# A change to a kernel

A Trainium2 kernel in Tile. Each change is traced through the code before it is run; then its result is given, and at the end why.

## The inputs

From the reference program:

~~~python
D_MODEL = 1024
BATCH = 1
SEQ = 512
DEPTH = 1
GRID_W = 64
N_HEADS = 16
HEAD_DIM = D_MODEL // N_HEADS
ATTN_WIDTH = N_HEADS * HEAD_DIM
WIN_ROWS = 8
WIN_COLS = 16
Q_COLS = 16
K_COLS = 32
N_CBLK = GRID_W // Q_COLS
LRU_WIDTH = D_MODEL
LRU_BLOCKS = 16
LRU_BLOCK = LRU_WIDTH // LRU_BLOCKS
LRU_C = 8.0
CONV_W = 4
CONV_LEFT = 2
D_FF = 2816
FFN_RES = 0.5
EPS = 1e-6
IN_WIDTH = 2 * LRU_WIDTH + 3 * ATTN_WIDTH + 2 * D_MODEL
kernel_name = 'hybrid_rglru_natten_macaron_block'
_drawn_inputs = setup_inputs
def setup_inputs(seed: int = 0) -> dict:
    key = jax.random.key(seed)
    ks = jax.random.split(key, 20)
    f32 = jnp.float32
    nrm = lambda k, shape, s: jax.random.normal(k, shape, f32) * s
    u = jax.random.uniform(ks[10], (DEPTH, 2, LRU_WIDTH), f32, minval=0.9, maxval=0.999)
    sg = u ** (1.0 / LRU_C)
    lru_lambda = jnp.log(sg) - jnp.log1p(-sg)
    return {
        'x': jax.random.normal(ks[0], (BATCH, SEQ, D_MODEL), f32),
        'norm_ffn1': 1.0 + nrm(ks[1], (DEPTH, D_MODEL), 0.02),
        'w_ffn1_gu': nrm(ks[2], (DEPTH, D_MODEL, 2 * D_FF), D_MODEL ** -0.5),
        'w_ffn1_down': nrm(ks[3], (DEPTH, D_FF, D_MODEL), D_FF ** -0.5),
        'norm_mix': 1.0 + nrm(ks[4], (DEPTH, D_MODEL), 0.02),
        'w_in': nrm(ks[5], (DEPTH, D_MODEL, IN_WIDTH), D_MODEL ** -0.5),
        'conv_w': nrm(ks[6], (DEPTH, CONV_W, LRU_WIDTH), CONV_W ** -0.5),
        'conv_b': nrm(ks[7], (DEPTH, LRU_WIDTH), 0.01),
        'lru_w_gates': nrm(ks[8], (DEPTH, 2, 2, LRU_BLOCKS, LRU_BLOCK, LRU_BLOCK), LRU_BLOCK ** -0.5),
        'lru_b_gates': nrm(ks[9], (DEPTH, 2, 2, LRU_WIDTH), 0.1),
        'lru_lambda': lru_lambda,
        'q_norm': 1.0 + nrm(ks[11], (DEPTH, HEAD_DIM), 0.02),
        'k_norm': 1.0 + nrm(ks[12], (DEPTH, HEAD_DIM), 0.02),
        'rel_pos_bias': nrm(ks[13], (DEPTH, N_HEADS, 2 * WIN_ROWS - 1, 2 * WIN_COLS - 1), 0.1),
        'w_out': nrm(ks[14], (DEPTH, D_MODEL, D_MODEL), D_MODEL ** -0.5),
        'norm_ffn2': 1.0 + nrm(ks[15], (DEPTH, D_MODEL), 0.02),
        'w_ffn2_gu': nrm(ks[16], (DEPTH, D_MODEL, 2 * D_FF), D_MODEL ** -0.5),
        'w_ffn2_down': nrm(ks[17], (DEPTH, D_FF, D_MODEL), D_FF ** -0.5),
    }
def setup_inputs(seed=0):
    import zlib
    import numpy as np
    out = dict(_drawn_inputs(seed))
    spreads = {}
    factors = {'norm_ffn1': 5.866,
     'norm_mix': 6.441,
     'lru_b_gates': 4.611,
     'q_norm': 8.0,
     'k_norm': 8.0,
     'rel_pos_bias': 26.106,
     'norm_ffn2': 24.843,
     'conv_b': 5.657}
    for name, (base, spread) in spreads.items():
        noise = np.random.default_rng([zlib.crc32(name.encode()), seed]).standard_normal(out[name].shape)
        drawn = base * np.exp(spread * noise) if base else spread * noise
        out[name] = __import__('jax').numpy.asarray(drawn.astype(out[name].dtype))
    for name, factor in factors.items():
        out[name] = (out[name] * factor).astype(out[name].dtype)
    return out
~~~

## The kernel

This version passes the check below. Parts that the changes do not touch are left out, as marked.

~~~python
from contextlib import ExitStack, nullcontext
import numpy as np
import concourse.bass as bass
import concourse.tile as tile
from concourse import mybir
from concourse._compat import with_exitstack
from concourse.masks import make_identity
F32 = mybir.dt.float32
F32R = mybir.dt.float32r
AF = mybir.ActivationFunctionType
ALU = mybir.AluOpType
PSUM = bass.MemoryType.PSUM
AX = mybir.AxisListType
P = 128
T = 512
D = 1024
KT = D // P
DFF = 2816
FT = DFF // P
NH = 16
HD = 64
EPS = 1e-6
ROWS, GW = 8, 64
NCB, QC = 4, 16
KSTART = [0, 8, 24, 40]
BIAS = [slice(0, 192), slice(192, 448), slice(192, 448), slice(448, 640)]
EDGE = {0: (((0, 1), (1, 0)), 2), 3: (((2, 1), (1, 2)), 0)}
G = 8 * ROWS
SSTART = {0: 0, 3: 32}
CONV_W = 4
C_G1, C_GM, C_G2 = 0, 8, 16
C_CW, C_CB = 24, 56
C_BG = 64
C_LAM = 96
C_QN, C_KN = 112, 113
NSMALL = 114
LEAD_W = {0: 1, 1: 1, 2: 2, 4: 4}
NLEAD = 6
NPLAIN = 4, 0
DTAIL = 3
EHALF = 5
AHEAD = 4
NWARM = 8
GB_BATCH = (range(0, 4), range(4, 6), range(6, 7), range(7, 8))
ATT_LAG = 4, 2
LRU_PLAN = [
    ("root", range(4), range(39, 47)),
    ("scan", range(4), (42, 43, 44, 46, 47, 48, 49, 50)),
    ("cut", range(8), (0, 3, 8, 13, 18, 23, 41, 45)),
    ("fetch", range(8), (0, 4, 9, 14, 19, 24, 44, 48)),
    ("gates", range(8), (2, 7, 12, 17, 22, 27, 47, 51)),
    ("decay", range(4), range(29, 37)),
    ("use", range(6), (12, 13, 17, 18, 22, 23, 27, 28, 32, 33, 37, 38)),
    ("decay", range(4, 6), range(52, 56)),
    ("root", range(4, 6), (56, 56, 57, 57)),
    ("scan", range(4, 6), range(58, 62)),
    ("use", range(6, 8), (58, 59, 62, 63)),
    ("decay", range(6, 8), (60, 61, 64, 65)),
    ("root", range(6, 8), (66, 66, 67, 67)),
    ("scan", range(6, 8), range(68, 72)),
]
RATE = {
    "xr": {"att": 0.0, "lru": 2.75},
    "t0": {"att": 0.0, "lru": 3.25},
    "t1": {"att": 0.75, "tail": 0.75, "lru": 2},
    "g": {"att": 0.7, "tail": 0.7, "lru": 1.5, "v": 0.5, "prep": 0.25},
}
@with_exitstack
def block_kernel(ctx: ExitStack, tc, a, out):
    nc = tc.nc
    const = ctx.enter_context(tc.tile_pool(name="const", bufs=1))
    wpool = ctx.enter_context(tc.tile_pool(name="wpool", bufs=3))
    xpool = ctx.enter_context(tc.tile_pool(name="xpool", bufs=1))
    big = ctx.enter_context(tc.tile_pool(name="big", bufs=1))
    tiny = ctx.enter_context(tc.tile_pool(name="tiny", bufs=2))
    acc = ctx.enter_context(tc.tile_pool(name="acc", bufs=4, space=PSUM))
    aux = ctx.enter_context(tc.tile_pool(name="aux", bufs=4, space=PSUM))
    dram = ctx.enter_context(tc.tile_pool(name="dram", bufs=1, space=bass.MemoryType.DRAM))
    uid = [0]
    mark = {}
    def nm(s):
        uid[0] += 1
        return f"{s}_{uid[0]}"
    NBIG = 43
    def big_t(dt=F32, shape=(P, T), n="b"):
        return big.tile(list(shape), dt, tag="big", bufs=NBIG, name=nm(n))
    def pair_t():
        return big.tile([P, 2, T], F32, tag="pair", bufs=4, name=nm("pair"))
    def acc_t():
        return acc.tile([P, T], F32, tag="acc", name=nm("acc"))
    def aux_t():
        return aux.tile([P, T], F32, tag="aux", name=nm("aux"))
    small = const.tile([P, NSMALL], F32, name="small")
    nc.scalar.dma_start(small, a["small"])
    xd = dram.tile([KT, P, T], F32, name="xd")
    vd = [dram.tile([ROWS, GW, T], F32, name=nm("vd")) for _ in range(2)]
    xres = [None] * KT
    ident = const.tile([P, P], F32, name="ident")
    make_identity(nc, ident)
    ones = const.tile([P, P], F32, name="ones")
    nc.vector.memset(ones, 1.0)
    for _ in range(NWARM):
        nc.tensor.matmul(aux_t()[:, :P], ones, ones, start=True, stop=True)
    warm = const.tile([P, 1], F32, name="warm")
    nc.scalar.activation(warm, ones[:, 0:1], AF.Sqrt)
    def split(raw, H, L, act=True):
        if act:
            nc.scalar.activation(H, raw, AF.Copy)
        else:
            nc.vector.tensor_copy(H, raw)
        return nc.vector.tensor_tensor(L, raw, H.bitcast(F32), ALU.subtract)
    nld = [0]
    def raw_t():
        return wpool.tile([P, 1024], F32, tag="wraw", bufs=3, name=nm("wraw"))
    def hl_t():
        return (wpool.tile([P, 1024], F32R, tag="wh", bufs=4, name=nm("wh")),
                wpool.tile([P, 1024], F32R, tag="wl", bufs=4, name=nm("wl")))
    def load_w(src, n, act=True):
        raw = raw_t()
        H, L = hl_t()
        s = slice(0, n)
        ld = nc.sync.dma_start(raw[:, s], src[:, s])
        if nld[0] < 8:
            tc.keep_in_program_order(ld)
        nld[0] += 1
        with tc.high_priority():
            split(raw[:, s], H[:, s], L[:, s], act)
        return H, L
    def mm3(ps, wh, wl, xh, xl, first, last, skip=False):
        nc.tensor.matmul(ps, wh, xh, start=first, stop=False, skip_group_check=skip)
        nc.tensor.matmul(ps, wh, xl, start=False, stop=False, skip_group_check=skip)
        mark["mm"] = nc.tensor.matmul(ps, wl, xh, start=False, stop=last, skip_group_check=skip)
    def feat_chunk(src, nk, xh, xl, ps, k0, ktot, act=True, mid=None):
        H, L = load_w(src, nk * P, act)
        for k in range(nk):
            s = slice(k * P, (k + 1) * P)
            kk = k0 + k
            mm3(ps, H[:, s], L[:, s], xh[kk], xl[kk], kk == 0, kk == ktot - 1)
            if mid is not None and k == nk // 2 - 1:
                weave(mid)
    def make_xg(gcol, tag):
        xh, xl = [], []
        for k in range(KT):
            xh.append(xpool.tile([P, T], F32R, tag=f"xh{k}", name=nm("xh")))
            xl.append(xpool.tile([P, T], F32R, tag=f"xl{k}", name=nm("xl")))
        ssum = xpool.tile([P, T], F32, tag="ssum", name=nm("ssum"))
        def one(k):
            g = small[:, gcol + k : gcol + k + 1]
            x = xres[k]
            nc.scalar.activation(xh[k], x, AF.Copy, scale=g)
            return nc.vector.scalar_tensor_tensor(xl[k], x, g, xh[k].bitcast(F32), ALU.mult, ALU.subtract)
        def square(k):
            x = xres[k]
            if k == 0:
                nc.scalar.activation(ssum, x, AF.Square)
            else:
                sq = big_t(n="xsq")
                nc.scalar.activation(sq, x, AF.Square)
                nc.vector.tensor_tensor(ssum, ssum, sq, ALU.add)
        return xh, xl, ssum, one, square
    def rstd(ssum, lead=False):
        rcol, vx = rcol_of(ssum, lead)
        return spread(rcol), rcol, vx
    def rcol_of(ssum, lead=False, prev=None):
        pc = aux_t()
        vx = tiny.tile([P, NCB], F32, tag="vx", name=nm("vx"))
        if lead:
            for j in range(NCB):
                nc.tensor.matmul(pc[:, j : j + 1], ssum[:, j * P : (j + 1) * P], ones[:, 0:1], start=True, stop=True)
            nc.vector.tensor_scalar(vx, pc[:, 0:NCB], 1.0 / D, EPS, ALU.mult, ALU.add)
        else:
            for j in range(NCB):
                mm = nc.tensor.transpose(pc[:, j * P : (j + 1) * P], ssum[:, j * P : (j + 1) * P], ident)
                if prev is not None:
                    after(mm, prev)
            nc.vector.reduce_sum(vx, pc.rearrange("p (j f) -> p j f", j=NCB), axis=AX.X)
            nc.vector.tensor_scalar(vx, vx, 1.0 / D, EPS, ALU.mult, ALU.add)
        rcol = tiny.tile([P, NCB], F32, tag="rcol", name=nm("rcol"))
# ... lines 179 to 181 left out
    def spread(rcol, r=None, prev=None):
        ps = aux_t()
        for j in range(NCB):
            mm = nc.tensor.transpose(ps[:, j * P : (j + 1) * P], rcol[:, j : j + 1].to_broadcast([P, P]), ident)
            if prev is not None:
                after(mm, prev)
        if r is None:
            r = xpool.tile([P, T], F32, tag="rstd", name=nm("rstd"))
        nc.scalar.activation(r, ps, AF.Copy)
        return r
    def after(i, prev, sync=False):
        i, prev = getattr(i, "ins", i), getattr(prev, "ins", prev)
        tc.add_manual_dep(i, prev.name, mybir.DependencyInfo(
            mybir.DependencyClass.Sync if sync else mybir.DependencyClass.NoSync, mybir.DependencyReason.DATA), reason="order")
    def hold(i):
        after(i, mark["mm"])
        return i
    def sub(out_, in0, in1, neg=False):
        if neg:
            nc.vector.scalar_tensor_tensor(out_, in0, -1.0, in1, ALU.mult, ALU.subtract)
        else:
            nc.vector.tensor_tensor(out_, in0, in1, ALU.subtract)
    FORMS = "s1", "s2", "s4", "s3"
    def make_forms(xg):
        half = T // 2
        F, S = {}, {n: [] for n in FORMS}
        def raw(n, k):
# ... lines 209 to 214 left out
            elif n == "s2":
                sub(f, F["s1", k // 2][:, k % 2], x1[:, :half], True)
            elif n == "s4":
                sub(f, F["s2", k // 2][:, k % 2], x2[:, :half], True)
            else:
                sub(f, x1[:, :half], x1[:, half:])
        def cut(n):
            H, L = (big_t(F32R, n=n, shape=(P, 2, half)) for _ in range(2))
            mark["cut", n] = split(F[n, len(S[n]) // 2], H, L)
            S[n] += [(H[:, i], L[:, i]) for i in range(2)]
        return S, raw, cut
    def strassen(src, units, A, r, hs, ahead, late=None):
        half = T // 2
        prev = {}
        line, in_line = [], late is not None
        view = lambda t: t.rearrange("p (m t) -> p m t", m=2)
        def product(ps, w, form, first, last):
            H, L = w
            for m in range(2):
                o = ps[:, m * half : (m + 1) * half]
                for k in range(4):
                    c = slice((m * 4 + k) * P, (m * 4 + k + 1) * P)
                    xh_, xl_ = A[form][k]
                    for w_, x_ in ((H, xh_), (H, xl_), (L, xh_)):
                        mm = nc.tensor.matmul(
                            o, w_[:, c], x_, start=first and m + k == 0 and w_ is H and x_ is xh_,
                            stop=m + k == 4 and w_ is L, skip_group_check=True)
                        if line:
                            after(mm, line.pop())
            if in_line:
                line.append(mm)
        def operand(raw, form=None):
            w = hl_t()
            with tc.high_priority():
                lo = split(raw, *w)
            if form is not None:
                after(lo, mark["cut", form])
            return w
        def gate(t, tok):
            rr = r[:, tok].unsqueeze(1).to_broadcast([P, 2, half])
            s_ = big_t(n="s")
            nc.vector.tensor_tensor(view(s_), view(t), rr, ALU.mult)
            nc.scalar.activation(s_, s_, AF.Silu)
            return s_
        def put(u, s_, t, tok):
            for m in range(2):
                c = slice(m * half, (m + 1) * half)
                mark["h"] = nc.vector.tensor_tensor(hs[u * 2 + m][:, tok], s_[:, c], t[:, c], ALU.mult)
        def last_product(p):
            product(p["Z"], p["w"](), "a22", False, True)
            put(p["u"], gate(p["Z"], slice(half, T)), p["u7"], slice(half, T))
        def begin(u):
            a_ = raw_t()
            nc.sync.dma_start(a_, src[u, 0])
            Z = acc_t()
            product(Z, operand(a_), "a11", True, False)
            p1 = big_t(n="p1")
            with tc.high_priority():
                nc.scalar.activation(p1, Z, AF.Copy)
            return a_, Z, p1
        def add(u, t, i):
            with tc.high_priority():
                nc.gpsimd.dma_start(t, src[u, i], accum_op=ALU.add)
        def after_sum(t, o, form=None):
            with tc.high_priority():
                i = nc.vector.tensor_tensor(t, t, o, ALU.add)
            if form is not None:
                after(i, mark["cut", "s1"])
            return operand(t, form)
        def behind(u, form):
            return form if late is not None and u == 0 else None
        begun = {u: begin(u) for u in range(2)} if late is not None else {}
        first = set(begun)
        for u in range(units):
# ... lines 289 to 298 left out
            X, Y = acc_t(), aux_t()
            hs += [big_t(n="h") for _ in range(2)]
            last = u == units - 1
            def gate1():
                product(Y, w_c, "a12", True, True)
                nc.vector.tensor_tensor(p1, p1, Y, ALU.add)
                return None if u == 0 and late is not None else gate(p1, slice(0, half))
# ... lines 306 to 335 left out
    def ffn(wgu, ws, wd, xh, xl, S, ssum, plain, res, emit_out, lead=None, end=None):
# ... lines 337 to 378 left out
        def chunk(i):
            if i in pre:
                return pre.pop(i)
            ps = acc_t()
            feat_chunk(wgu[i], KT, xh, xl, ps, 0, KT)
            return ps
# ... lines 385 to 398 left out
        A = {"a11": quarter(0, slice(0, half)), "a12": quarter(4, slice(0, half)),
             "a22": quarter(4, slice(half, T)), **S}
        order = [(q, k) for q in range(2) for k in range(FT)]
        cuts = {}
        def ahead(n):
            while len(cuts) < min(n, len(order)):
                qk = order[len(cuts)]
                cuts[qk] = big_t(F32R, n="hh"), big_t(F32R, n="hl")
                split(hs[qk[1]], *cuts[qk])
        if r is None:
            r = xpool.tile([P, T], F32, tag="rstd", name=nm("rstd"))
            late = lambda prev: rcol_of(ssum, False, prev)[0], lambda rcol, prev: spread(rcol, r, prev)
        else:
            late = None
        strassen(ws, (FT - plain) // 2, A, r, hs, lambda: ahead(AHEAD), late)
        for q in range(2):
            outs = range(q * 4, q * 4 + 4)
            for i in range(2):
                t = pair_t()
                for m in range(2):
                    nc.sync.dma_start(t[:, m], res(q * 4 + i * 2 + m))
                    xres[q * 4 + i * 2 + m] = t[:, m]
            ps = [aux_t() if q == 0 else acc_t() for _ in outs]
            ws_ = []
            def put_in(i, k, last=FT - 1):
                H, L = ws_[k // 2]
                c = slice((k % 2) * T + i * P, (k % 2) * T + (i + 1) * P)
                mm3(ps[i], H[:, c], L[:, c], *cuts[q, k], k == 0, k == last)
            def put_half(o, i, k, tok, first, last):
                H, L = ws_[k // 2]
                c = slice((k % 2) * T + i * P, (k % 2) * T + (i + 1) * P)
                mm3(o, H[:, c], L[:, c], *(t[:, tok] for t in cuts[q, k]), first, last, True)
            for j in range(FT // 2):
                ws_.append(load_w(wd[q, j], 1024))
                ahead(q * FT + 2 * j + 2 + AHEAD)
                if j < FT // 2 - DTAIL:
                    for k in (2 * j, 2 * j + 1):
                        for i in range(4):
                            put_in(i, k)
            for i, m in enumerate(outs):
                if end is not None and m == KT - 1:
                    break
                for k in range(FT - 2 * DTAIL, FT):
# ... lines 442 to 450 left out
        t, o, p2 = big_t(n="dn"), big_t(n="o"), aux_t()[:, :half]
        t0, t1 = slice(0, half), slice(half, T)
        def scaled(p, tok):
            nc.vector.scalar_tensor_tensor(t[:, tok], p, -0.5, r[:, tok], ALU.mult, ALU.mult)
        for k in range(k0, FT):
            put_half(ps[i][:, t0], i, k, t0, False, k == FT - 1)
        for k in range(k0, FT):
            put_half(p2, i, k, t1, k == k0, k == FT - 1)
        scaled(ps[i][:, t1], t1)
        nc.vector.tensor_tensor(o[:, t1], t[:, t1], x[:, t1], ALU.add)
        scaled(ps[i][:, t0], t0)
        nc.vector.tensor_tensor(o[:, t0], t[:, t0], x[:, t0], ALU.add)
        end(t0, o)
        scaled(p2, t1)
        nc.vector.tensor_tensor(o[:, t1], o[:, t1], t[:, t1], ALU.add)
        end(t1, o)
    lanes = {"att": [], "tail": [], "lru": [], "v": [], "prep": []}
    due = {"att": 0.0, "tail": 0.0, "lru": 0.0, "v": 0.0, "prep": 0.0}
    def weave(rate):
        for ln, n in rate.items():
            q = lanes[ln]
            due[ln] += n
            while due[ln] >= 1 and q:
                try:
                    next(q[0])
                    due[ln] -= 1
                except StopIteration:
                    q.pop(0)
            if not q:
                due[ln] = 0.0
    def until(ln, done):
        while lanes[ln] and not done():
            weave({ln: 1.0})
    xh, xl, ssum, one, square = make_xg(C_G1, "a")
    def load_pairs():
        for k in range(KT):
            if k % 2 == 0:
                q = pair_t()
            xres[k] = q[:, k % 2]
    load_pairs()
    def scaled(gcol, k):
        t = big_t(n="xg")
        nc.scalar.activation(t, xres[k], AF.Copy, scale=small[:, gcol + k : gcol + k + 1])
        return t
    class Forms:
        def __init__(self, gcol):
            self.gcol, self.xg = gcol, []
            self.S, self.raw, self.cut = make_forms(self.xg)
        def tile(self, k):
            self.xg.append(scaled(self.gcol, k))
            if k >= KT // 2:
                for n in FORMS:
                    self.raw(n, k - KT // 2)
        def finish(self):
            for n in FORMS:
                self.cut(n)
    forms = Forms(C_G1)
    def lead_step(k):
        square(k)
        forms.tile(k)
    def lead(k):
        tc.keep_in_program_order(nc.sync.dma_start(xres[k], a["x"][k]))
    nxt = {}
    def out1(m, ps):
        if not nxt:
            nxt["v"] = make_xg(C_GM, "b")
        nc.vector.tensor_tensor(xres[m], ps, xres[m], ALU.add)
        nxt["v"][3](m)
        nxt["v"][4](m)
        nc.sync.dma_start(xd[m], xres[m])
    ffn(a["w1gu"], a["w1s"], a["w1d"], xh, xl, forms.S, ssum, NPLAIN[0], lambda m: a["x"][m], out1,
        (lead, one, lead_step, lambda: (forms.finish(), forms.finish())))
    xh, xl, ssum = nxt["v"][:3]
    lam = small[:, C_LAM : C_LAM + 16]
    nlam = const.tile([P, 16], F32, name="nlam")
    after(nc.vector.tensor_scalar(nlam, lam, -1.0, None, ALU.mult), mark["h"])
    ab = const.tile([P, 16], F32, name="ab")
    nc.vector.tensor_tensor(ab, lam, nlam, ALU.max)
    ex = const.tile([P, 16], F32, name="ex")
    nc.scalar.activation(ex, ab, AF.Exp, scale=-1.0)
    z = const.tile([P, 16], F32, name="z")
    nc.vector.tensor_scalar(z, ex, 2.0, None, ALU.add)
    nc.vector.reciprocal(z, z)
    nc.vector.tensor_tensor(z, z, ex, ALU.mult)
    z2 = const.tile([P, 16], F32, name="z2")
    nc.vector.tensor_tensor(z2, z, z, ALU.mult)
    pol = const.tile([P, 16], F32, name="pol")
# ... lines 538 to 542 left out
    sp = const.tile([P, 16], F32, name="sp")
    nc.vector.tensor_scalar(sp, nlam, 0.0, None, ALU.max)
    nc.vector.scalar_tensor_tensor(sp, pol, 2.0, sp, ALU.mult, ALU.add)
    sp4 = const.tile([P, 16], F32, name="sp4")
    nc.vector.tensor_scalar(sp4, sp, 4.0, None, ALU.mult)
    sn8 = const.tile([P, 16], F32, name="sn8")
    nc.vector.tensor_scalar(sn8, sp, -8.0, None, ALU.mult)
    gq8 = const.tile([P, 1], F32, name="gq8")
# ... lines 551 to 553 left out
    def perm(ap):
        return ap.rearrange("p (r j c) -> p j r c", r=ROWS, j=NCB)
    def blk(ap):
        return ap.rearrange("p (j r c) -> p j r c", r=ROWS, j=NCB)
    xc = [None] * KT
    def conv(f, ps, r):
        xp = big.tile([P, T + 4], F32, tag="pt", bufs=2, name=nm("xp"))
        nc.gpsimd.memset(xp[:, 0:2], 0.0)
        nc.gpsimd.memset(xp[:, T + 2 : T + 4], 0.0)
        with tc.high_priority():
            nc.vector.tensor_tensor(perm(xp[:, 2 : T + 2]), blk(ps), blk(r), ALU.mult)
        y = big_t(n="xc")
        w = lambda k: small[:, C_CW + f * 4 + k : C_CW + f * 4 + k + 1]
        nc.scalar.activation(y, xp[:, 0:T], AF.Identity, scale=w(0), bias=small[:, C_CB + f : C_CB + f + 1])
        for k in range(1, CONV_W):
            mark["xr"] = nc.vector.scalar_tensor_tensor(y, xp[:, k : k + T], w(k), y, ALU.mult, ALU.add)
        xc[f] = y
    def lru():
        got, evicted, cuts, wts, fwd = {}, [], {}, {}, {}
        run = [None, None, None]
        def act(kind, i):
            hold(i)
            if kind == "tanh":
                kind = "exp" if run[0] == "sqrt" else run[0]
            if kind != run[0]:
                run[0], run[2] = kind, run[1]
            if run[2] is not None:
                after(i, run[2])
            run[1] = i
        def fetch(f):
            wts[f] = load_w(a["wgate"][f], 2 * P)
        def cut(f):
            cuts[f] = big_t(F32R, n="ch"), big_t(F32R, n="cl")
            split(xc[f], *cuts[f])
        def gates(f):
            ps = [[aux_t() for _ in range(2)] for _ in range(2)]
            W, X = wts.pop(f), cuts.pop(f)
            mm = None
            for d in range(2):
                c = slice(d * P, (d + 1) * P)
                for w, x in ((0, 1), (1, 0), (0, 0)):
                    for b in range(2):
                        o = slice(b * HD, (b + 1) * HD)
                        prev, mm = mm, nc.tensor.matmul(
                            ps[d][b], W[w][o, c], X[x][o], start=x == 1, stop=w + x == 0)
                        if prev is not None:
                            after(mm, prev)
                        elif evicted:
                            after(mm, evicted[-1], True)
            for d in range(2):
                q = C_BG + f * 4 + d * 2
                both = pair_t()
                for b in range(2):
                    i = nc.scalar.activation(both[:, b], ps[d][b], AF.Sigmoid, bias=small[:, q + b : q + b + 1])
                    act("sigmoid", i)
                evicted.append(i)
                r, ix = (big_t(n="gate") for _ in range(2))
                for g, t in enumerate((r, ix)):
                    for b in range(2):
                        nc.gpsimd.dma_start(t[b * HD : (b + 1) * HD], both[g * HD : (g + 1) * HD, b])
                got[f, d] = r, ix
        def use(f, d):
            r, ix = got[f, d]
            hold(nc.vector.tensor_tensor(ix, ix, xc[f], ALU.mult))
            th = big_t(n="th")
            act("tanh", nc.scalar.activation(th, r, AF.Tanh, scale=sp4[:, f * 2 + d : f * 2 + d + 1]))
            got[f, d] = r, ix, th
        def decay(f, d):
            r, ix, _ = got[f, d]
            act("exp", nc.scalar.activation(r, r, AF.Exp, scale=sn8[:, f * 2 + d : f * 2 + d + 1]))
            nc.vector.scalar_tensor_tensor(ix, r, 1.0, ix, ALU.add, ALU.mult)
        def root(f, d):
            _, ix, th = got[f, d]
            act("sqrt", nc.scalar.activation(th, th, AF.Sqrt))
            nc.vector.tensor_tensor(ix, ix, th, ALU.mult)
        def scan(f, d):
            av, ix, th = got.pop((f, d))
            if d == 0:
                fwd[f] = th
                i = hold(nc.vector.tensor_tensor_scan(th, av, ix, 0.0, ALU.mult, ALU.add))
            else:
                i = hold(nc.vector.tensor_tensor_scan(th[:, ::-1], av[:, ::-1], ix[:, ::-1], 0.0, ALU.mult, ALU.add))
            if "kl" in mark:
                after(i, mark["kl"])
            if d == 1:
                nc.vector.tensor_tensor(fwd[f], fwd[f], th, ALU.add)
                A[f] = fwd[f]
        plan = {}
        for fn, fs, steps in LRU_PLAN:
            units = list(fs) if fn in ("fetch", "cut", "gates") else [(f, d) for f in fs for d in range(2)]
            for u, step in zip(units, steps, strict=True):
                plan.setdefault(step, []).append((fn, u))
        do = dict(fetch=fetch, cut=cut, gates=gates, use=use, decay=decay, root=root, scan=scan)
        for step in range(max(plan) + 1):
            for fn, u in plan.get(step, []):
                do[fn](*(u if isinstance(u, tuple) else (u,)))
            yield
    A = [None] * KT
    rb = None
    for f in range(KT):
        ps = acc_t()
        feat_chunk(a["wxr"][f], KT, xh, xl, ps, 0, KT)
        if f == 0:
            rb, rcol, vx = rstd(ssum)
            epsv = const.tile([P, NCB], F32, name="epsv")
            nc.vector.tensor_scalar(epsv, vx, EPS, None, ALU.mult)
        conv(f, ps, rb)
        if f == 0:
            lanes["lru"].append(lru())
        weave(RATE["xr"])
    V = {}
    def tok_group(w, hf):
        pss = [acc_t() for _ in range(NCB)]
        for kp in range(4):
            H, L = load_w(a["wqkv"][w * 2 + hf, kp], 1024)
            for j in range(NCB):
                tj = slice(j * P, (j + 1) * P)
                for k in range(2):
                    kk = kp * 2 + k
                    s = slice(k * T, (k + 1) * T)
                    nc.tensor.matmul(pss[j], xh[kk][:, tj], H[:, s], start=kk == 0, stop=False)
                    nc.tensor.matmul(pss[j], xl[kk][:, tj], H[:, s], start=False, stop=False)
                    mark["mm"] = nc.tensor.matmul(pss[j], xh[kk][:, tj], L[:, s], start=False, stop=kk == KT - 1)
            if kp < 3:
                weave(RATE[phase[0]])
        return pss
    def qk_raw(w, hf, st):
        raws = []
        for ps in tok_group(w, hf):
            t = big_t(n="qk")
            with tc.high_priority():
                copy = nc.scalar.activation(t, ps, AF.Copy)
            raws.append(t)
        for j, t in enumerate(raws):
            sq = big_t(n="sq")
            after(nc.scalar.activation(sq, t, AF.Square), copy)
            nc.vector.reduce_sum(st[:, w, j, :], sq.rearrange("p (h d) -> p h d", d=HD), axis=AX.X)
        weave(RATE[phase[0]])
        return raws
    def v_get(hf):
        for j, ps in enumerate(tok_group(2, hf)):
            t = big_t(n="v")
            with tc.high_priority():
                nc.vector.tensor_scalar(t, ps, rcol[:, j : j + 1], None, ALU.mult)
            V[hf, 2 * j] = t
        for j in range(NCB):
            nc.sync.dma_start(vd[hf][:, j * QC : (j + 1) * QC, :], V[hf, 2 * j])
        lanes["v"].append(v_more(hf))
        if hf == 0:
            until("v", lambda: False)
        weave(RATE[phase[0]])
    def v_more(hf):
        for j in range(3):
            t = big_t(n="vs")
            nc.gpsimd.dma_start(t, vd[hf][:, j * QC + 8 : j * QC + 24, :])
            V[hf, 2 * j + 1] = t
            yield
        for n, (own, single) in EDGE.items():
            ta, te = big_t(n="va"), big_t(n="ve")
            nc.gpsimd.memset(te, 0.0)
            for h in range(2):
                for t, half, g in ((ta, 0, own[h][0]), (ta, 1, own[h][1]), (te, h, single)):
                    c = KSTART[n] + g * 8
                    nc.gpsimd.dma_start(
                        t[half * HD : (half + 1) * HD].rearrange("p (f h d) -> p f h d", h=2, d=HD)[:, :, h],
                        vd[hf][:, c : c + 8, :].rearrange("r c (f h d) -> r c f h d", h=2, d=HD)[:, :, :, h])
                yield
            V[hf, "own", n], V[hf, "single", n] = ta, te
    bms = {}
    def bias(g):
        for hp in range(2):
            bms[g, hp] = tiny.tile([P, 640], F32, tag="bm", bufs=4, name=nm("bm"))
            ld = nc.gpsimd.dma_start(bms[g, hp], a["rpb"][g * 2 + hp])
            if g == 0:
                after(ld, mark["xr"])
    def turn_qk(raws, st, qd):
        rq = tiny.tile([P, 2, NCB, 8], F32, tag="rq", name=nm("rq"))
        for w in range(2):
            for j in range(NCB):
                hold(nc.vector.tensor_scalar(rq[:, w, j, :], st[:, w, j, :], 1.0 / HD, epsv[:, j : j + 1],
                                             ALU.mult, ALU.add))
        hold(nc.scalar.activation(rq, rq, AF.Sqrt))
        nc.vector.reciprocal(rq, rq)
        yield
        for w in range(2):
            for j in range(NCB):
                t = raws[w][j].rearrange("p (h d) -> p h d", d=HD)
                hold(nc.vector.tensor_tensor(t, t, rq[:, w, j, :].unsqueeze(2).to_broadcast([P, 8, HD]), ALU.mult))
                t2 = big_t(n="qkt")
                nc.vector.transpose(
                    t2.rearrange("p (c f i) -> p f c i", c=NCB, i=32), raws[w][j].rearrange("p (f c i) -> p f c i", c=NCB, i=32))
                for ab in range(NCB):
                    nc.gpsimd.dma_start(
                        qd[w].rearrange("(c i) j a x -> j a i c x", c=NCB)[j, ab],
                        t2[ab * 32 : (ab + 1) * 32].rearrange("p (c x) -> p c x", c=NCB))
                if j % 2 == 1:
                    yield
    def heads(hf, qd):
        xs = {}
        def fetch(fi):
            for w in range(2):
                xs[w, fi] = big_t(n="xqk")
                nc.sync.dma_start(
                    xs[w, fi].rearrange("p (x i) -> p x i", i=32),
                    qd[w].rearrange("p j a (f i) -> f p (j a) i", i=32)[fi])
        until("prep", lambda: False)
        fetch(0)
        yield
        qk, rss, soft, PTs = {}, {}, {}, {}
        def start(fi):
            if fi < 3:
                fetch(fi + 1)
            xq, xk = (xs.pop((w, fi)).rearrange("p (j a i) -> p j a i", j=NCB, i=32) for w in range(2))
            xk = xk.rearrange("p j a (r c) -> p j a r c", r=2)
            rev = lambda t: t.rearrange("p (j t) -> p j t", j=NCB)[:, :, ::-1].rearrange("p j (a i) -> p j a i", i=32)
            rows = lambda t: t.rearrange("p (a r j c) -> p j a r c", a=NCB, r=2, j=NCB)
            qh, ql, kh, kl = (big_t(F32R, n=n) for n in ("qh", "ql", "kh", "kl"))
            hold(nc.scalar.activation(rev(qh), xq, AF.Copy, scale=gq8))
            with tc.high_priority():
                nc.vector.scalar_tensor_tensor(rev(ql), xq, gq8, rev(qh.bitcast(F32)), ALU.mult, ALU.subtract)
            hold(nc.scalar.activation(rows(kh), xk, AF.Copy))
            with tc.high_priority():
                mark["kl"] = nc.vector.tensor_tensor(rows(kl), xk, rows(kh.bitcast(F32)), ALU.subtract)
            grid = lambda t: t.rearrange("p (r c) -> p r c", r=ROWS)
            qk[fi] = qh, ql, grid(kh), grid(kl)
        def scores(fi, n2s):
            qh, ql, kh, kl = qk[fi]
            if 0 in n2s:
                rss[fi] = tiny.tile([P, 2, NCB], F32, tag="rs", name=nm("rs"))
# ... lines 783 to 799 left out
            for n2, hp in [(n2, hp) for n2 in n2s for hp in range(2)]:
# ... lines 801 to 803 left out
                nmx = tiny.tile([P, 2], F32, tag="nmx", bufs=4, name=nm("nmx"))
                parts = []
                for i in range(2):
                    n = n2 * 2 + i
                    w = BIAS[n].stop - BIAS[n].start
                    pt = soft[fi, n2][n not in EDGE][:, hp * w : (hp + 1) * w]
                    parts.append(pt)
                    so_ = so[:, i * 256 : i * 256 + w]
                    o = i * 256 + (ROWS * (KSTART[n] - SSTART[n]) if n in EDGE else 0)
                    with tc.high_priority():
                        nc.vector.tensor_tensor_reduce(
                            so_, ps[hp][:, o : o + w], bm[:, BIAS[n]],
                            -1.0, 3.0e38, ALU.add, ALU.min, nmx[:, i : i + 1])
                    if n in EDGE and hp == (n == 0):
                        pt, so_ = (t.rearrange("p (g k) -> p g k", k=G) for t in (pt, so_))
                        pt = pt[:, ::-1]
                    nc.scalar.activation(pt, so_, AF.Exp, scale=-1.0, bias=nmx[:, i : i + 1],
                                         accum_out=rs[:, hp, n : n + 1])
                nc.vector.reciprocal(rs[:, hp, n2 * 2 : n2 * 2 + 2], rs[:, hp, n2 * 2 : n2 * 2 + 2])
                for i, pt in enumerate(parts):
                    n = n2 * 2 + i
                    nc.scalar.activation(pt, pt, AF.Copy, scale=rs[:, hp, n : n + 1])
            return mm
        def ship(fi, n2):
            outer, inner = soft.pop((fi, n2))
            t = big.tile([P, NCB, 7, 32], F32, tag="pt", bufs=2, name=nm("pt"))
            sub = lambda b, n: b[:, : n * P].rearrange("p (q c i) -> p q c i", q=n, i=32)
# ... lines 831 to 833 left out
            d = dram.tile([P, NCB, 7 * 32], F32, tag="pd", bufs=4, name=nm("pd"))
            nc.sync.dma_start(d, t.rearrange("p c q i -> p c (q i)"))
            PT = big.tile([P, NCB, 7, 32], F32, tag="PT", bufs=5, name=nm("PT"))
            for j in range(4):
                q = slice(j * 32, (j + 1) * 32)
                nc.gpsimd.dma_start(PT[:, j].rearrange("p q i -> p (q i)"), d[q].rearrange("i c x -> c i x"))
            PTs[fi, n2] = PT.rearrange("p a q i -> p q a i")
        def apply(fi, behind=None):
            until("v", lambda: (hf, "own", 3) in V)
            pv = aux_t()
            for n in range(NCB):
                PT = PTs[fi, n // 2]
                for half in range(2):
# ... lines 847 to 850 left out
                    for h2 in range(2):
                        q = 4 + (1 if half else h2 * 2) if n in EDGE else h2 * 2 + half
                        mm = nc.tensor.matmul(
                            pv[h2 * HD : (h2 + 1) * HD, n * P : (n + 1) * P],
                            vt[:, (fi * 2 + h2) * HD : (fi * 2 + h2 + 1) * HD],
                            PT[:, q],
                            start=half == 0, stop=half == 1)
                        if behind is not None:
                            after(mm, behind)
                            behind = None
            at = big_t(n="att")
            with tc.high_priority():
                nc.scalar.activation(
                    at.rearrange("p (j t) -> p j t", j=NCB), pv.rearrange("p (j t) -> p j t", j=NCB)[:, :, ::-1], AF.Copy)
            att[hf * 4 + fi] = at
        units = [(fi, (n2,)) for fi in range(4) for n2 in range(2)] if hf == 0 else [(fi, (0, 1)) for fi in range(4)]
        start(0)
        yield
        LC = ATT_LAG[hf]
        for i, (fi, n2s) in enumerate(units):
            behind = scores(fi, n2s)
            if i >= LC and 1 in units[i - LC][1]:
                apply(units[i - LC][0], behind)
            for n2 in n2s:
                ship(fi, n2)
            if 0 in n2s:
                if fi < 3:
                    start(fi + 1)
                if hf * 4 + fi + 1 < KT:
                    bias(hf * 4 + fi + 1)
            if phase[0] == "g":
                yield
                if hf == 1:
                    yield
            yield
        def rest():
            for fi, n2s in units[-LC:]:
                if 1 in n2s:
                    apply(fi)
                yield
                yield
        lanes["tail"].append(rest())
    att = [None] * KT
    phase = ["t0"]
    bias(0)
    for hf in range(2):
        st = tiny.tile([P, 2, NCB, 8], F32, tag="st", name=nm("st"))
        raws = [qk_raw(0, hf, st), qk_raw(1, hf, st)]
        qd = [dram.tile([P, NCB, NCB, P], F32, tag="qd", bufs=4, name=nm("qd")) for _ in range(2)]
        v_get(hf)
        lanes["att" if hf == 0 else "prep"].append(turn_qk(raws, st, qd))
        lanes["att"].append(heads(hf, qd))
        phase[0] = "t1" if hf == 0 else "g"
    def gates(w, fs, fn, scale=1.0):
        q = [pair_t() for _ in range((len(fs) + 1) // 2)]
        for i, f in enumerate(fs):
            ps = acc_t()
            feat_chunk(a["wg3"][w * KT + f], KT, xh, xl, ps, 0, KT, f % 2 == 0, RATE[phase[0]])
            with tc.high_priority():
                nc.vector.tensor_tensor(q[i // 2][:, i % 2], ps, rb, ALU.mult)
            weave(RATE[phase[0]])
        for i, t in enumerate(q):
            n = min(2, len(fs) - 2 * i)
            nc.scalar.activation(t[:, :n], t[:, :n], fn, scale=scale)
        return [(f, q[i // 2][:, i % 2]) for i, f in enumerate(fs)]
    for w, fn, scale in ((0, AF.Gelu_apprx_tanh, 1.0), (1, AF.Tanh, 0.5)):
        for fs in (range(0, 4), range(4, 8)):
            for f, t in gates(w, fs, fn, scale):
                until("lru", lambda: A[f] is not None)
                if w == 0:
                    o = big_t(n="A")
                    nc.vector.tensor_tensor(blk(o), blk(t), perm(A[f]), ALU.mult)
                    A[f] = o
# ... lines 924 to 926 left out
    for fs in GB_BATCH:
        for f, t in gates(2, fs, AF.Tanh, 0.5):
            while att[f] is None:
                weave({"att": 1.0, "tail": 1.0})
            nc.vector.scalar_tensor_tensor(t, t, 1.0, att[f], ALU.add, ALU.mult)
            nc.vector.tensor_tensor(t, t, A[f], ALU.add)
            H = big_t(F32R, n="yh")
            L = big_t(F32R, n="yl")
            split(t, H, L)
            yh.append(H)
            yl.append(L)
    nxt = {}
    load_pairs()
    forms = Forms(C_G2)
    for m in range(KT):
        nc.sync.dma_start(xres[m], xd[m])
        ps = acc_t()
        feat_chunk(a["wout"][m], KT, yh, yl, ps, 0, KT)
        if not nxt:
            nxt["v"] = make_xg(C_G2, "c")
        with tc.high_priority() if m == KT - 1 else nullcontext():
            nc.vector.scalar_tensor_tensor(xres[m], ps, 0.5, xres[m], ALU.mult, ALU.add)
            nxt["v"][3](m)
            forms.tile(m)
            if m in (5, 7):
                forms.finish()
        nxt["v"][4](m)
        nc.sync.dma_start(xd[m], xres[m])
    xh, xl, ssum = nxt["v"][:3]
    def out2(m, ps):
        o = big_t(n="o")
        nc.vector.tensor_tensor(o, ps, xres[m], ALU.add)
        nc.sync.dma_start(out[m], o)
    ffn(None, a["w2s"], a["w2d"], xh, xl, forms.S, ssum, NPLAIN[1], lambda m: xd[m], out2,
        end=lambda tok, o: nc.sync.dma_start(out[KT - 1][:, tok], o[:, tok]))
def layouts(inp):
    f = lambda n: np.asarray(inp[n])
# ... lines 964 to 967 left out
    def feat(w):
        k, n = w.shape
        return con(w.reshape(k // P, P, n // P, P).transpose(2, 1, 0, 3)).reshape(n // P, P, k)
# ... lines 971 to 981 left out
    o["wxr"] = feat(w[:, 0])
    o["wg3"] = np.concatenate([feat(w[:, c]) for c in (1, 5, 6)], 0)
    qkv = w[:, 2:5].reshape(4, 2, P, 3, 2, T)
    o["wqkv"] = con(qkv.transpose(3, 4, 0, 2, 1, 5)).reshape(6, 4, P, 2 * T)
# ... lines 986 to 990 left out
    o["small"] = con(np.concatenate([
# ... lines 992 to 994 left out
        np.tile(f("q_norm")[0], 2)[:, None], np.tile(f("k_norm")[0], 2)[:, None]], 1))
    rp = f("rel_pos_bias")[0]
    kinds = []
    for n in (0, 1, 3):
        w, g = (24, 8) if n in EDGE else (2 * QC, QC)
        t = np.full((NH, ROWS, QC, w // g, ROWS, g), -1.0e30, rp.dtype)
        for p in range(QC):
            c = n * QC + QC - 1 - p
            cs = min(max(c - 8, 0), GW - 16)
            for k in range(cs, cs + 16):
                kg, kc = divmod(k - KSTART[n], g)
                for r in range(ROWS):
                    t[:, r, p, kg, :, kc] = rp[:, r : r + ROWS, k - c + 15]
        kinds.append(t.reshape(NH, P, ROWS * w))
    o["rpb"] = con(np.concatenate(kinds, 2))
    return o
def kernel(**inputs):
# ... lines 1012 to 1015 left out
    aps = {
        n: nc.dram_tensor(n, v.shape, mybir.dt.from_np(v.dtype), kind="ExternalInput").ap()
        for n, v in arrays.items()
    }
    out = nc.dram_tensor("out", (KT, P, T), F32, kind="ExternalOutput").ap()
# ... lines 1021 to 1026 left out
~~~

## The check

Each version is built for the chip and then run in the instruction-level simulator with its race detector on. The run must end, and the outputs must be finite and agree with the reference within bounds. A version can fail by a data race, a semaphore race, a deadlock, NaN or inf, wrong values, a read of memory that it has not written, or a refusal by the build. The simulator fills memory that was never written with NaN and refuses most reads of bytes that still belong to an earlier tile. Tile gives a tile its slot at its first write; tiles of one tag take their slots in the order in which the code first writes them, while other ready work may be reordered; a deadlock over slots is found when the kernel is built.

## Change 1, to the kernel above

~~~diff
--- before.py
+++ after.py
@@ -61,9 +61,9 @@
 ]
 RATE = {
     "xr": {"att": 0.0, "lru": 2.75},
-    "t0": {"att": 0.0, "lru": 3.25},
-    "t1": {"att": 0.75, "tail": 0.75, "lru": 2},
-    "g": {"att": 0.7, "tail": 0.7, "lru": 1.5, "v": 0.5, "prep": 0.25},
+    "t0": {"att": 0.0, "lru": 3, "prep": 1.25},
+    "t1": {"att": 0.75, "tail": 0.75, "lru": 2, "prep": 1.25},
+    "g": {"att": 0.7, "tail": 0.7, "lru": 1.5, "v": 0.5, "prep": 1.25},
 }
 @with_exitstack
 def block_kernel(ctx: ExitStack, tc, a, out):
@@ -81,7 +81,7 @@
     def nm(s):
         uid[0] += 1
         return f"{s}_{uid[0]}"
-    NBIG = 43
+    NBIG = 39
     def big_t(dt=F32, shape=(P, T), n="b"):
         return big.tile(list(shape), dt, tag="big", bufs=NBIG, name=nm(n))
     def pair_t():
@@ -726,7 +726,7 @@
             ld = nc.gpsimd.dma_start(bms[g, hp], a["rpb"][g * 2 + hp])
             if g == 0:
                 after(ld, mark["xr"])
-    def turn_qk(raws, st, qd):
+    def turn_qk(raws, st, qd, ahead):
         rq = tiny.tile([P, 2, NCB, 8], F32, tag="rq", name=nm("rq"))
         for w in range(2):
             for j in range(NCB):
@@ -735,35 +735,36 @@
         hold(nc.scalar.activation(rq, rq, AF.Sqrt))
         nc.vector.reciprocal(rq, rq)
         yield
-        for w in range(2):
-            for j in range(NCB):
+        for j in range(NCB):
+            t2 = pair_t().rearrange("p a b -> p (a b)")
+            for w in range(2):
                 t = raws[w][j].rearrange("p (h d) -> p h d", d=HD)
                 hold(nc.vector.tensor_tensor(t, t, rq[:, w, j, :].unsqueeze(2).to_broadcast([P, 8, HD]), ALU.mult))
-                t2 = big_t(n="qkt")
                 nc.vector.transpose(
-                    t2.rearrange("p (c f i) -> p f c i", c=NCB, i=32), raws[w][j].rearrange("p (f c i) -> p f c i", c=NCB, i=32))
-                for ab in range(NCB):
-                    nc.gpsimd.dma_start(
-                        qd[w].rearrange("(c i) j a x -> j a i c x", c=NCB)[j, ab],
-                        t2[ab * 32 : (ab + 1) * 32].rearrange("p (c x) -> p c x", c=NCB))
-                if j % 2 == 1:
-                    yield
+                    t2.rearrange("p (c f w i) -> p w f c i", c=NCB, f=4, w=2)[:, w],
+                    raws[w][j].rearrange("p (f c i) -> p f c i", c=NCB, i=32))
+            nc.sync.dma_start(qd[j], t2)
+            yield
+        if ahead:
+            fetch(qd, 0)
+    xs = {}
+    def fetch(qd, fi):
+        t = xs[fi] = big.tile([P, NCB * NCB, 2, 32], F32, tag="xqk", bufs=2, name=nm("xqk"))
+        for c in range(NCB):
+            nc.sync.dma_start(
+                t[c * 32 : (c + 1) * 32].rearrange("p g w i -> p g (w i)"),
+                qd.rearrange("j (a i) c f x -> c f i (j a) x", a=NCB)[c, fi])
     def heads(hf, qd):
-        xs = {}
-        def fetch(fi):
-            for w in range(2):
-                xs[w, fi] = big_t(n="xqk")
-                nc.sync.dma_start(
-                    xs[w, fi].rearrange("p (x i) -> p x i", i=32),
-                    qd[w].rearrange("p j a (f i) -> f p (j a) i", i=32)[fi])
         until("prep", lambda: False)
-        fetch(0)
-        yield
+        if 0 not in xs:
+            fetch(qd, 0)
+            yield
         qk, rss, soft, PTs = {}, {}, {}, {}
         def start(fi):
             if fi < 3:
-                fetch(fi + 1)
-            xq, xk = (xs.pop((w, fi)).rearrange("p (j a i) -> p j a i", j=NCB, i=32) for w in range(2))
+                fetch(qd, fi + 1)
+            x = xs.pop(fi).rearrange("p (j a) w i -> p w j a i", j=NCB)
+            xq, xk = x[:, 0], x[:, 1]
             xk = xk.rearrange("p j a (r c) -> p j a r c", r=2)
             rev = lambda t: t.rearrange("p (j t) -> p j t", j=NCB)[:, :, ::-1].rearrange("p j (a i) -> p j a i", i=32)
             rows = lambda t: t.rearrange("p (a r j c) -> p j a r c", a=NCB, r=2, j=NCB)
@@ -896,16 +897,16 @@
     for hf in range(2):
         st = tiny.tile([P, 2, NCB, 8], F32, tag="st", name=nm("st"))
         raws = [qk_raw(0, hf, st), qk_raw(1, hf, st)]
-        qd = [dram.tile([P, NCB, NCB, P], F32, tag="qd", bufs=4, name=nm("qd")) for _ in range(2)]
+        qd = dram.tile([NCB, P, NCB, 4, 64], F32, tag="qd", bufs=2, name=nm("qd"))
+        lanes["prep"].append(turn_qk(raws, st, qd, hf == 0))
         v_get(hf)
-        lanes["att" if hf == 0 else "prep"].append(turn_qk(raws, st, qd))
         lanes["att"].append(heads(hf, qd))
         phase[0] = "t1" if hf == 0 else "g"
     def gates(w, fs, fn, scale=1.0):
         q = [pair_t() for _ in range((len(fs) + 1) // 2)]
         for i, f in enumerate(fs):
             ps = acc_t()
-            feat_chunk(a["wg3"][w * KT + f], KT, xh, xl, ps, 0, KT, f % 2 == 0, RATE[phase[0]])
+            feat_chunk(a["wg3"][w * KT + f], KT, xh, xl, ps, 0, KT, True, RATE[phase[0]])
             with tc.high_priority():
                 nc.vector.tensor_tensor(q[i // 2][:, i % 2], ps, rb, ALU.mult)
             weave(RATE[phase[0]])
~~~

### Trace

1. The hunks in order.
 - `RATE`: `t0` lru 3.25 → 3; a `prep` rate of 1.25 in `t0` and `t1`; `g` prep 0.25 → 1.25. This alters where lane steps land in the code.
 - `NBIG`: tag "big" goes from 43 to 39 slots of [128, 512] F32 (2 KiB per partition).
 - `turn_qk`: new parameter `ahead`; q and k of one j share one tile of tag "pair" (bufs=4), replacing eight "qkt" tiles of tag "big"; one `nc.sync` DMA per j into `qd[j]`.
 - `xs`, `fetch`: moved out of `heads`; new tag "xqk", [P, 16, 2, 32] F32, bufs=2; four DMAs per fetch.
 - `heads`/`start`: read x from the combined tile.
 - Half loop: one `qd` tile [4, P, 4, 4, 64], bufs=2; `turn_qk` goes to lane "prep" before `v_get`.
 - `gates`: `split` always on ScalarE for H.

2. Space. "big" loses 4 × 2048 = 8192 bytes per partition. "xqk" adds 16·2·32·4 = 4096 bytes × 2 = 8192. The sum does not change, so space closes.

3. Names. `fetch` in `turn_qk` is resolved when the generator runs, after `def fetch` has executed. `lru` has its own local `fetch(f)`, so its `dict(fetch=fetch...)` is untouched. For hf=0, `turn_qk` has five yields; the four weaves of `v_get(0)` at 1.25 give 5 nexts, and the sixth next, in the first weave of `t1`, runs `fetch(qd, 0)` before `heads(0)` starts. `heads(0)` pops 0 to 3, and `heads(1)` then finds no key 0 and fetches. The keys close.

4. Layout of `qd`. The t2 free index is (c, f, w, i) with 4·4·2·32 = 1024 elements, as in the pair tile. `qd[j]` is [P, 4, 4, 64], also 1024 per partition. The fetch reads `"j (a i) c f x -> c f i (j a) x"` at [c, fi]: shape [32, 16, 64], against destination [32, 16, (w i) = 64]. Partition a·32+i of t2 holds block row a transposed within 32×32, so token block a and feature i agree with the earlier `t2[ab * 32 : ...]` form. Destination partitions c·32..c·32+31 come from dim 0. Shapes close.

5. Engine rules. The VectorE transpose output `[:, w]` is a strided SBUF view in 32-wide runs, and the input keeps its old view. The Trainium skill's VectorE page says the DVE transpose works on 32×32 blocks, which this keeps. The DMAs are plain copies on the sync queue. No illegal operand shows.

6. "big" slots: does the LRU plan still fit 39? The lane steps have to be placed first. In "xr" the lane is appended at f=0, so 8 weaves × 2.75 = 22 steps: 0 to 21. In "t0" each `tok_group` weaves after kp 0, 1, 2, and once more at its end. With rate 3, weave n runs steps 22+3(n−1) to 24+3(n−1): weave 1 is 22–24, weave 4 is 31–33, weave 6 is 37–39, weave 7 is 40–42. In `qk_raw` the four `raws` are written before the group's last weave, so q's four tiles come before weave 4 in code order.

7. Count of live tiles by the plan.
 - `xc`: eight tiles from `conv`; xc[f] is last read by `use(f, 1)`.
 - `gates(f)`: `r, ix` for two d, four tiles per f. Steps 2, 7, 12, 17, 22, 27 serve f=0..5: 24 tiles. Both stay in `got` until `scan`.
 - `use(f, d)`: one `th` each. By step 28, f=0..3: 8 tiles; steps 32, 33, 37, 38 add four, 12 in all.
 - `scan` starts at step 42, and nothing before it releases r, ix or th: `decay` and `root` write in place.
 After step 28: 24 + 8 + xc4..xc7 = 36. The q raws make 40, already above 39. At `th` of (5, 1), step 38, which is written after the raws: 24 + 12 + 4 raws + xc6, xc7 = 42, with xc4 and xc5 counted as freed.

8. Does the overrun dissolve because later work can run early? A count above the slots need not block if later instructions needing no new "big" tile release old ones. The candidates are:
 - xc4, xc5: the `use` product `ix *= xc[f]` needs no new slot, so it may run early. Already deducted.
 - xc6, xc7: read by `cut(6)`, `cut(7)` at steps 41 and 45, whose "ch"/"cl" are later "big" tiles. Not freeable first.
 - q raws: `turn_qk` needs `nc.scalar.activation(rq, rq, AF.Sqrt)` over both w, so it needs k's statistics, from k's raws and "sq", written before weave 8 and therefore later in the tag's order. Not freeable.
 - f0..f3 tiles: freed by `scan`, whose `ix` must first be multiplied by `th` after its Sqrt in `root`.

9. Can `root(0, 0)` run before `th` of (5, 1) has a slot? Its data would allow it, so `act` has to be followed. Step 27 leaves run[0]="sigmoid"; the tanh at 27 and 28 takes that kind. Step 29 is "exp". Tanh at 32, 33, 37, 38 meets `kind = "exp" if run[0] == "sqrt" else run[0]` and so stays "exp"; each sets `run[1] = i`. At step 39 kind "sqrt" differs, so `run[2] = run[1]`, the tanh of (5, 1), and `after(i, run[2])` puts every root behind it. No scan of f0..f3 can therefore run before that tanh, and that tanh writes the tile that makes 42.

10. The cycle: tanh (5, 1) needs a slot out of 39; 42 tiles must be held at once; the only early releases are scans; scans need roots; roots wait for tanh (5, 1). The tag's order also blocks letting it pass earlier tiles, since the raws are first written before it.

11. Agreement with the passing constant 43: the old rate gives floor(22 + 3.25n) steps, 38 after weave 5 and 41 after weave 6, so step 38 again follows the q raws; 42 ≤ 43 fits. Step 41's "ch"/"cl" raise the code-order count to 44, but roots and scans need none of these, so scan (0, 0) frees tiles first. The old kernel closes; the new one is short by three.

12. Do the tiles moved off "big" help here? The removed "qkt" tiles of hf=0 and the per-w "xqk" tiles were written in the attention lane, whose rate in `t0` is 0.0; the "qkt" tiles of hf=1 came later, in lane "prep". They were not live at step 38, so moving them gains nothing at this peak.

13. Remaining places, briefly. "pair": `q` in `gates` holds at most two per batch, with LRU `both` and t2 transient; t2's consumer is one DMA. No cycle shows. The `gates` split on ScalarE computes the same H and L. The part of `tok_group` that is printed is enough for the weave count; the left-out lines of `heads` come later.

14. Weighing: the layout and keys hold, but 42 simultaneously needed "big" tiles against 39 slots, with the release chained behind the waiting write, is met on every schedule while the build assigns slots. The forecast is a deadlock over slots found at build.

Verdict before the run: it deadlocks (chance of passing: 5 in 100).

### Result

The version deadlocked.

~~~text
DeadlockException: Deadlock detected!
Tile bm_949_5382 (needed by I-5383, InstDMACopy from kernel.py::726) is waiting for a slot of tag 'bm' of pool 'tiny' (bufs=4); all of that tag's slots are held by bm_710_4218, bm_711_4220, bm_896_5144, bm_897_5146.
Tile th_767_4471 (needed by I-4472, InstActivation from kernel.py::619) is waiting for a slot of tag 'big' of pool 'big' (bufs=39); all of that tag's slots are held by gate_615_3809, gate_616_3810, gate_618_3818, gate_619_3819, gate_636_3893, gate_637_3894, gate_639_3902, gate_640_3903, gate_663_4017, gate_664_4018, gate_666_4026, gate_667_4027, gate_692_4147, gate_693_4148, gate_695_4156, gate_696_4157, gate_725_4276, gate_726_4277, gate_728_4285, gate_729_4286, gate_745_4356, gate_746_4357, gate_748_4365, gate_749_4366, qk_758_4441, qk_759_4443, qk_760_4445, qk_761_4447, th_668_4033, th_677_ [cut]
Tile acc_802_4662 (needed by I-4672, InstMatmult from kernel.py::674) is waiting for a slot of tag 'acc' of pool 'acc' (bufs=4); all of that tag's slots are held by acc_768_4473, acc_769_4474, acc_770_4475, acc_771_4476.
Tile wh_838_4828 (needed by I-4831, InstActivation from kernel.py::108) is waiting for a slot of tag 'wh' of pool 'wpool' (bufs=4); all of that tag's slots are held by wh_797_4650, wh_807_4667, wh_820_4738, wh_824_4755.
Tile wraw_868_5006 (needed by I-5009, InstDMACopy from kernel.py::122) is waiting for a slot of tag 'wraw' of pool 'wpool' (bufs=3); all of that tag's slots are held by wraw_837_4827, wraw_841_4869, wraw_862_4962.
If the tiles on a line above must be live at the same time, raise bufs= for their tag or give some of them another tag.
  line 1022, in kernel: with tile.TileContext(nc) as tc:
~~~

## Trying a fix

Steps 7 to 10 found it: th_767 waits on all 39 "big" slots, held by 24 gate tiles, qk_758 to qk_761 and others, the list being cut. A repair can take three or more of the 42 off "big"; hf=0's q raws fit the still idle, equally large "xqk" slots.

~~~diff
--- before.py
+++ after.py
@@ -680,6 +680,11 @@
     def qk_raw(w, hf, st):
         raws = []
-        for ps in tok_group(w, hf):
-            t = big_t(n="qk")
+        for j, ps in enumerate(tok_group(w, hf)):
+            if w == 0 and hf == 0:
+                if j % 2 == 0:
+                    both = big.tile([P, 2, T], F32, tag="xqk", bufs=2, name=nm("qk"))
+                t = both[:, j % 2]
+            else:
+                t = big_t(n="qk")
             with tc.high_priority():
                 copy = nc.scalar.activation(t, ps, AF.Copy)
~~~

At step 38 "big" then needs 38 of 39 slots, so the tanh, roots and scans can proceed. The two 4096-byte "xqk" slots are free until fetch(qd, 0), which follows the last transpose of the raws, and total space is unchanged. The risk is a later peak: heads(0) now overlaps the end of the LRU lane and the second half's raws, with only about two slots spare by the printed lines. A pass is more likely than not. Chance of passing: 69 in 100.

The patched version passed the check.

The pass confirms that moving the q raws of `hf == 0` to "xqk" removes the deadlock, and that later peaks fit 39 "big" slots; the patched version was not run on a chip. It cures the fault and adds no check-only order. It uses up the idle "xqk" room in that phase: `fetch(qd, 0)` now takes the slot of the first two q raws, which costs no further wait, since it reads `qd` and so follows their transposes anyway. Moving some `th` tiles off "big" would be another place to mend.

## Why change 1 failed

A tile waits until a slot of its tag is free, a rule that the error message itself states. The case turns on `act` in `lru`: at the switch to "sqrt", `run[2] = run[1]` puts every root behind the last tanh, so no scan can free a slot for a tanh that still lacks one. Before the change, `NBIG = 43` covered the peak of 42 with one slot to spare. The patched version needs 38 of 39 there, the same margin.

On a chip. The build stops while the instructions are being ordered, so no program exists and nothing reaches a chip.

The trace in hindsight. The forecast was right, by the right mechanism. Steps 7 to 9 decided it: the lives of the gate, `th` and raw tiles, and the `act` chain that puts roots behind the tanh of (5, 1).

Step 10 takes the count at the peak and names the tanh of (5, 1), which is not the write that stops. By the naming counter that is the tanh of (4, 1), plan step 33: 24 gate tiles, 4 raws and 9 `th` are held, which with xc[6] and xc[7] makes 39, so it would be the 40th. The tanh of (5, 1) would have been the 42nd. That xc[6] and xc[7] fill the last two slots stays inferred.

Step 13 speaks of a part of `tok_group` that is printed, but `tok_group` is printed whole; the left-out lines of `heads` did not carry the count. The patched version's pass bears out that the count of "big" tiles was the fault, since it changes only where four raws are held.

To carry over. When a change cuts the slots of a shared tag, count the tiles still live at each write between two releases, and follow the ordering edges (here `act` and `run`) to see whether the releasing instruction stands behind a write that needs a slot.
